# A change to a kernel

A Trainium2 kernel in Tile for eight cores. Each change is traced through the code before it is run; then its result is given, and at the end why.

## The inputs

From the reference program:

~~~python
D_MODEL = 1024
BATCH = 1
SEQ = 1024
DEPTH = 2
N_A_LAYERS = DEPTH // 2
N_B_LAYERS = DEPTH - N_A_LAYERS
A_HEADS = 16
A_HEAD_DIM = D_MODEL // A_HEADS
A_QKV_WIDTH = 3 * A_HEADS * A_HEAD_DIM
Q_BLOCK = 128
B_GROUPS = ((128, 1), (512, 4), (2048, 16))
B_N_GROUPS = len(B_GROUPS)
B_HEADS_PER_GROUP = 8
B_HEAD_DIM = 64
B_WINDOW_STEPS = 128
B_Q_WIDTH = B_N_GROUPS * B_HEADS_PER_GROUP * B_HEAD_DIM
B_OUT_WIDTH = B_HEADS_PER_GROUP * B_HEAD_DIM
B_KV_WIDTH = 2 * B_Q_WIDTH
ALIBI_TOTAL_HEADS = B_N_GROUPS * B_HEADS_PER_GROUP
D_FF = 2816
CONV_WIDTH = 3
RMS_EPS = 1e-6
kernel_name = "yoco_fox_dilated_convffn_hybrid"
_drawn_inputs = setup_float32
def setup_float32(seed: int = 0) -> dict:
    key = jax.random.key(0)
    ks = jax.random.split(key, 16)
    f32 = jnp.float32
    def nrm(k, shape, fan_in):
        return jax.random.normal(k, shape, f32) * (fan_in ** -0.5)
    def gain(k, shape):
        return 1.0 + 0.05 * jax.random.normal(k, shape, f32)
    return {
        "x": jax.random.normal(ks[0], (BATCH, SEQ, D_MODEL), f32),
        "a_w_in": nrm(ks[1], (N_A_LAYERS, D_MODEL, A_QKV_WIDTH + A_HEADS), D_MODEL),
        "a_b_f": 2.0 + 0.1 * jax.random.normal(ks[2], (N_A_LAYERS, A_HEADS), f32),
        "a_w_out": nrm(ks[3], (N_A_LAYERS, A_HEADS * A_HEAD_DIM, D_MODEL), A_HEADS * A_HEAD_DIM),
        "b_w_q": nrm(ks[4], (N_B_LAYERS, D_MODEL, B_Q_WIDTH), D_MODEL),
        "b_w_out": nrm(ks[5], (N_B_LAYERS, B_OUT_WIDTH, D_MODEL), B_OUT_WIDTH),
        "kv_norm_g": gain(ks[6], (D_MODEL,)),
        "w_kv": nrm(ks[7], (D_MODEL, B_KV_WIDTH), D_MODEL),
        "mix_norm_g": gain(ks[8], (DEPTH, D_MODEL)),
        "ffn_norm_g": gain(ks[9], (DEPTH, D_MODEL)),
        "ffn_w_up": nrm(ks[10], (DEPTH, D_MODEL, 2 * D_FF), D_MODEL),
        "ffn_conv_w": nrm(ks[11], (DEPTH, CONV_WIDTH, 2 * D_FF), CONV_WIDTH),
        "ffn_conv_b": 0.02 * jax.random.normal(ks[12], (DEPTH, 2 * D_FF), f32),
        "ffn_w_down": nrm(ks[13], (DEPTH, D_FF, D_MODEL), D_FF),
        "final_norm_g": gain(ks[14], (D_MODEL,)),
    }
def setup_float32(seed=0):
    import zlib
    import numpy as np
    out = dict(_drawn_inputs(seed))
    spreads = {}
    factors = {'kv_norm_g': 3.212, 'ffn_conv_b': 2.865}
    for name, (base, spread) in spreads.items():
        noise = np.random.default_rng([zlib.crc32(name.encode()), seed]).standard_normal(out[name].shape)
        drawn = base * np.exp(spread * noise) if base else spread * noise
        out[name] = __import__('jax').numpy.asarray(drawn.astype(out[name].dtype))
    for name, factor in factors.items():
        out[name] = (out[name] * factor).astype(out[name].dtype)
    return out
def setup_inputs():
    return {k: jnp.asarray(v).astype(jnp.bfloat16) for k, v in setup_float32(0).items()}
~~~

## The kernel

This version passes the check below. Parts that the changes do not touch are left out, as marked.

~~~python
import numpy as np
import ml_dtypes
import concourse.bass as bass
import concourse.tile as tile
from concourse import mybir
RG = [list(range(8))]
BF = mybir.dt.bfloat16
F32 = mybir.dt.float32
ACT = mybir.ActivationFunctionType
ALU = mybir.AluOpType
AX = mybir.AxisListType
NEG = -1e30
LOG = None
def input_shard_spec():
    return {}
def _split3(v):
    v = v.astype(np.float32)
    hi = v.astype(ml_dtypes.bfloat16)
    r = v - hi.astype(np.float32)
    mid = r.astype(ml_dtypes.bfloat16)
    lo = (r - mid.astype(np.float32)).astype(ml_dtypes.bfloat16)
    return hi, mid, lo
# ... lines 23 to 55 left out
def kernel(tc, ins, outs):
    nc = tc.nc
    out = outs[0]
    mm = nc.tensor.matmul
    V, S, G = nc.vector, nc.scalar, nc.gpsimd
    ident_d = nc.inline_tensor(np.eye(128, dtype=np.float32).astype(ml_dtypes.bfloat16), name="ident_c")
    tri = np.tril(np.ones((128, 128), np.float32)).T
    f32c = np.concatenate(
        [-tri, -np.ones((128, 128), np.float32),
         (np.arange(128)[:, None] % 64 == np.arange(128)[None, :] % 64).astype(np.float32) / 1024.0], axis=1)
    f32c_d = nc.inline_tensor(np.ascontiguousarray(f32c), name="f32_c")
    cm_d = nc.inline_tensor(
        np.where(np.tril(np.ones((128, 128))) > 0, 0.0, NEG).astype(ml_dtypes.bfloat16), name="cmask_c")
    alibi_d = nc.inline_tensor(_alibi_table(), name="alibi_c")
    mask_d = nc.inline_tensor(_mask_table(), name="mask_c")
    pid = nc.partition_id(engines=[mybir.EngineType.SP, mybir.EngineType.Activation])
    from contextlib import ExitStack
    with ExitStack() as es:
        es.enter_context(tc.manual_schedule(engines={mybir.EngineType.SP, mybir.EngineType.PE, mybir.EngineType.Activation, mybir.EngineType.DVE}))
        cp = es.enter_context(tc.sbuf_pool(name="consts", bufs=1))
        wp = es.enter_context(tc.sbuf_pool(name="wts", bufs=1))
        ap_ = es.enter_context(tc.sbuf_pool(name="acts", bufs=1))
        sp = es.enter_context(tc.sbuf_pool(name="small", bufs=4))
        pp = es.enter_context(tc.psum_pool(name="psum", bufs=1))
        S.preload_act_table_set("natural_log_exp_and_others")
        ident = cp.tile([128, 128], BF, name="ident")
        x_sb = [wp.tile([128, 1024], BF, name="x_in", tag="wd", bufs=8) for t in range(8)]
        w_in = wp.tile([128, 8, 386], BF, name="w_in", tag="wqkv")
        wi = ins["a_w_in"][0].rearrange("(k p) n -> p k n", p=128)
        def load_x(t):
            nc.sync.dma_start(out=x_sb[t][:], in_=ins["x"][0, 128 * t:128 * t + 128, :])
        load_x(0)
        nc.scalar.dma_start(out=ident[:], in_=ident_d[:, :])
        gains = cp.tile([128, 5, 8], BF, name="gains")
        nc.scalar.dma_start(out=gains[:, 0, :], in_=ins["mix_norm_g"][0].rearrange("(k p) -> p k", p=128))
        for t in range(1, 4):
            load_x(t)
        nc.sync.dma_start(out=w_in[:, :, 256:384], in_=wi[:, :, bass.ds(pid * 128 + 2048, 128)])
        nc.sync.dma_start(out=w_in[:, :, 384:386], in_=wi[:, :, bass.ds(pid * 2 + 3072, 2)])
        for j in range(2):
            nc.sync.dma_start(out=w_in[:, :, 128 * j:128 * j + 128], in_=wi[:, :, bass.ds(pid * 128 + 1024 * j, 128)])
        bft = cp.tile([128, 2], BF, name="bft")
        nc.sync.dma_start(out=bft[:], in_=ins["a_b_f"][0:1, bass.ds(pid * 2, 2)].to_broadcast([128, 2]))
        for t in range(4, 8):
            load_x(t)
        f32t = cp.tile([128, 3, 128], F32, name="f32t")
        nc.sync.dma_start(out=f32t[:], in_=f32c_d[:, :].rearrange("p (a b) -> p a b", a=3))
        ntri, nones, comb = f32t[:, 0, :], f32t[:, 1, :], f32t[:, 2, :]
        cmask = cp.tile([128, 128], BF, name="cmask")
        nc.sync.dma_start(out=cmask[:], in_=cm_d[:, :])
        for j, ap in ((1, ins["ffn_norm_g"][0]), (2, ins["kv_norm_g"]), (3, ins["mix_norm_g"][1]), (4, ins["ffn_norm_g"][1])):
            nc.sync.dma_start(out=gains[:, j, :], in_=(ap if j != 2 else ins["kv_norm_g"][:]).rearrange("(k p) -> p k", p=128))
        xr = [ap_.tile([128, 512], BF, name=f"xr{h}", tag="xr", bufs=2) for h in range(2)]
        for h in range(2):
            for dh in range(2):
                nc.sync.dma_start(out=xr[h][64 * dh:64 * dh + 64, :],
                                  in_=ins["x"][0, bass.ds(pid * 64 + 512 * h, 64), 512 * dh:512 * dh + 512])
        def load_ffn(l):
            cwb = sp.tile([128, 3, 2, 4], BF, name="cwb", tag="cwb", bufs=2)
            G.memset(cwb[:], 0.0)
            cws = ins["ffn_conv_w"][l].rearrange("t (w c) -> c w t", w=2)
            cbs = ins["ffn_conv_b"][l].rearrange("(w c) -> c w", w=2)
            for ct in range(3):
                n = 128 if ct < 2 else 96
                off = pid * 352 + 128 * ct
                for w in range(2):
                    nc.sync.dma_start(out=cwb[0:n, ct, w, 0:3], in_=cws[bass.ds(off, n), w, :])
                nc.sync.dma_start(out=cwb[0:n, ct, :, 3], in_=cbs[bass.ds(off, n), :])
            wu = wp.tile([128, 8, 704], BF, name=f"w_up{l}", tag="w_up", bufs=1)
            src = ins["ffn_w_up"][l].rearrange("(k p) n -> p k n", p=128)
            for w in range(2):
                load(wu[:, :, 352 * w:352 * w + 352], src[:, :, bass.ds(pid * 352 + 2816 * w, 352)])
            return wu, cwb
        loads = []
        def load(dst, src):
            d = nc.sync.dma_start(out=dst, in_=src)
            if len(loads) >= 2:
                tc.add_manual_dep(d.ins, loads[-2].ins.name,
                                  mybir.DependencyInfo(mybir.DependencyClass.Sync, mybir.DependencyReason.DATA), reason="pace")
            loads.append(d)
        w_outA = wp.tile([128, 8, 1024], BF, name="w_outA", tag="wo")
        for e in range(4):
            load(w_outA[:, 2 * e:2 * e + 2, :], ins["a_w_out"][0, 256 * e:256 * e + 256, :].rearrange("(k p) n -> p k n", p=128))
        mhalf = cp.tile([128, 1], F32, name="mhalf")
        V.memset(mhalf[:], -0.5)
        g32 = cp.tile([128, 5, 8], F32, name="g32")
        pre = cp.tile([128, 8, 2], F32, name="pre")
        V.memset(pre[:, 0, :], 0.0)
        lf = cp.tile([128, 8, 2], F32, name="lf")
        halo = cp.tile([128, 6, 2], BF, name="halo")
        dbl = [pp.tile([128, 1024], F32, name=f"dbl{j}") for j in range(2)]
        sgl = [pp.tile([128, 512], F32, name=f"sgl{j}") for j in range(4)]
        def pair(hd):
            return dbl[hd[1]]
        def bank(hd):
            return (dbl if hd[0] == "d" else sgl)[hd[1]][:, 0:512]
        HOP = 0.25
        free = {}
        ev = {}
# ... lines 155 to 157 left out
        gens = []
        def add(prio, gen, at=0.0):
            g = [prio, gen, at, None, None, 0.0]
            gens.append(g)
            advance(g, None)
        def advance(g, val):
            try:
                g[3] = g[1].send(val)
            except StopIteration:
                gens.remove(g)
# ... lines 168 to 195 left out
        def ready(g, e):
            return g[2] - HOP if e == g[4] and g[2] == g[5] else g[2]
        def run():
            while gens:
# ... lines 200 to 219 left out
                if LOG is not None:
                    LOG.append((start, c, e, g[0], g[1].__name__))
                g[2] = start + c + HOP
                g[4], g[5] = e, g[2]
                advance(g, e)
        def exch(h, dst, src, **pat):
            with tc.collective(replica_groups=RG, shared_outs=[dst], sems=1, stream=h) as cc:
                (recv,) = cc.sems
                inc = cc.remote_dma_broadcast_einops(dst, src, remote_sem=recv, **pat)
                cc.wait_inc(recv, inc, acquire=[dst])
        hT0 = [ap_.tile([128, 8, 512], BF, name="hT", tag="hT", bufs=3) for h in range(2)]
        Qa = [ap_.tile([70, 1024], BF, name=f"Qa{i}", tag="qk", bufs=6) for i in range(2)]
        Ka = [ap_.tile([70, 1024], BF, name=f"Ka{i}", tag="qk", bufs=6) for i in range(2)]
        VA = ap_.tile([128, 8, 128], BF, name="VA", tag="vv", bufs=1)
        for i in range(2):
            V.memset(Qa[i][64:67, :], 1.0)
        def g_norm(t):
            h = t // 4
            yield ("act", 1.05)
            junk = ap_.tile([128, 1024], BF, name="junk", tag="gs", bufs=2)
            ss = sp.tile([128, 1], F32, name="ss", tag=f"ss{t}", bufs=1)
            S.activation(junk[:], x_sb[t][:], ACT.Square, scale=1.0 / 32.0, accum_out=ss[:])
            yield ("dve", 0.07)
            rstd = sp.tile([128, 1], F32, name="rstd", tag=f"rstd{t}", bufs=1)
            V.tensor_scalar_add(ss[:], ss[:], 1e-6)
            yield ("pool", 0.55)
            G.tensor_tensor(rstd[:], ss[:], mhalf[:], ALU.pow)
            xh = yield ("get", "xn")
            ix = xh[1]
            yield ("dve", 0.4)
            xn = ap_.tile([128, 1024], BF, name="xn", tag=("fa0", "fa1", "gr")[ix], bufs=(1, 1, 2)[ix])
            V.tensor_scalar_mul(xn[:], x_sb[t][:], rstd[:])
            bk = yield ("get", "any")
            yield ("pe", 0.55)
            pt = bank(bk).bitcast(BF)
            for k in range(8):
                nc.tensor.transpose(pt[:, 128 * k:128 * k + 128], xn[:, 128 * k:128 * k + 128], ident[:])
            yield ("put", xh)
            e = yield ("any", 0.95, 0.62)
            dst = hT0[h][:, :, 128 * (t % 4):128 * (t % 4) + 128]
            (S.copy if e == "act" else V.tensor_copy)(dst, pt.rearrange("p (k s) -> p k s", k=8))
            yield ("put", bk)
            yield ("sig", ("hT0", t))
        def g_fold(a, b, name):
            yield ("dve", 0.6)
            V.tensor_mul(w_in[:, :, a:b], w_in[:, :, a:b], gains[:, 0, :].unsqueeze(2).to_broadcast([128, 8, b - a]))
            yield ("sig", name)
        def g_vg(h):
            hs = slice(512 * h, 512 * h + 512)
# ... lines 269 to 271 left out
            for t in range(4):
                yield ("ev", ("hT0", 4 * h + t))
                yield ("pe", 0.56)
                o = vz[:, 512 * (t // 2) + 130 * (t % 2):512 * (t // 2) + 130 * (t % 2) + 130]
                for k in range(8):
                    mm(o, hT0[h][:, k, 128 * t:128 * t + 128], w_in[:, k, 256:386], start=(k == 0), stop=(k == 7))
            vv = vz[:].rearrange("p (a b) -> p a b", a=2)[:, :, 0:260].rearrange("p a (t e) -> p a t e", t=2)
            yield ("dve", 0.2)
            z = sp.tile([128, 4, 2], F32, name="z", tag=f"z{h}", bufs=1)
            V.tensor_add(z[:].rearrange("p (a t) e -> p a t e", a=2), vv[:, :, :, 128:130], bft[:].unsqueeze(1).unsqueeze(1).to_broadcast([128, 2, 2, 2]))
            na = sp.tile([128, 4, 2], F32, name="na", tag=f"na{h}", bufs=1)
            V.scalar_tensor_tensor(na[:], z[:], -1.0, z[:], ALU.mult, ALU.min)
            yield ("act", 0.45)
            e = sp.tile([128, 4, 2], F32, name="e", tag=f"e{h}", bufs=1)
            S.activation(e[:], na[:], ACT.Exp)
            l1 = sp.tile([128, 4, 2], F32, name="l1", tag=f"l1{h}", bufs=1)
# ... lines 288 to 300 left out
            c3 = sp.tile([128, 8, 3], BF, name="c3", tag=f"c3{h}", bufs=1)
            r1 = sp.tile([128, 8], F32, name="r1", tag="r1")
            r2 = sp.tile([128, 8], F32, name="r2", tag="r2")
# ... lines 304 to 317 left out
        def g_qk(h, j):
            hs = slice(512 * h, 512 * h + 512)
            dst, sc = ((Qa, 0.125), (Ka, 1.0))[j]
            yield ("ev", f"fold{j}")
            for t in range(4):
                yield ("ev", ("hT0", 4 * h + t))
            bk = yield ("get", "any")
            p = bank(bk)
            for k in range(8):
                if k % 4 == 0:
                    yield ("pe", 1.06)
                mm(p, w_in[:, k, 128 * j:128 * j + 128], hT0[h][:, k, :], start=(k == 0), stop=(k == 7))
            yield ("act", 0.5)
            S.activation(dst[0][0:64, hs], p[0:64, :], ACT.Copy, scale=sc)
            yield ("dve", 0.6)
            V.tensor_scalar_mul(dst[1][0:64, hs], p[64:128, :], sc)
            yield ("put", bk)
            yield ("sig", ("qk", h, j))
        oT_send = [ap_.tile([128, 512], BF, name="oTs", tag="oTs", bufs=2) for h in range(2)]
        unitsA = [(h, 4 * h + q, i) for h in range(2) for q in range(4) for i in range(2)]
        left = {}
        def g_laneA(n):
            while unitsA:
# ... lines 341 to 359 left out
                nm = sp.tile([128, 1], F32, name="nm", tag=f"nm{n}", bufs=2)
# ... lines 361 to 363 left out
                P = ap_.tile([128, 1152], BF, name="P", tag=f"P{ph[1]}", bufs=1)
                l = sp.tile([128, 1], F32, name="l", tag=f"l{n}", bufs=2)
# ... lines 366 to 377 left out
                PT = ap_.tile([128, 1152], BF, name="PT", tag=f"PT{ph[1]}", bufs=1)
                (S.copy if e == "act" else V.tensor_copy)(PT[:, 0:nk], sb[:, 0:nk])
                rl = sp.tile([128, 1], F32, name="rl", tag=f"rl{n}", bufs=2)
# ... lines 381 to 387 left out
                osb = ap_.tile([128, 64], BF, name="osb", tag=f"osb{n}", bufs=1)
                S.activation(osb[:], o, ACT.Copy, scale=rl[:])
                yield ("pe", 0.07)
                ot = sb[64 * i:64 * i + 64, 256:384]
                nc.tensor.transpose(ot, osb[:], ident[:])
                yield ("dve", 0.13)
                V.tensor_copy(oT_send[h][64 * i:64 * i + 64, 128 * (q % 4):128 * (q % 4) + 128], ot)
                yield ("put", bk)
                left[h] = left.get(h, 8) - 1
                if left[h] == 0:
                    yield ("sig", ("attnA", h))
        def g_rstd(xo, bk, h):
            yield ("act", 0.62)
            junk = ap_.tile([128, 512], BF, name="junk2", tag="junk2", bufs=1)
            ss = sp.tile([128, 1], F32, name="ss2", tag=f"ss2{h}", bufs=2)
            S.activation(junk[:], xo[:], ACT.Square, accum_out=ss[:])
            yield ("pe", 0.25)
            tp = bank(bk)[:, 0:1]
            mm(tp, comb, ss[:], start=True, stop=True)
            yield ("dve", 0.08)
            ms = sp.tile([128, 1], F32, name="ms", tag=f"ms{h}", bufs=2)
            V.tensor_scalar_add(ms[:], tp, 1e-6)
            yield ("pool", 0.6)
            rstd = sp.tile([128, 1], F32, name="rstd2", tag=f"rstd2{h}", bufs=2)
            G.tensor_tensor(rstd[:], ms[:], mhalf[:], ALU.pow)
            return rstd
        def g_resid(bk, r):
            yield ("dve", 0.63)
            xo = ap_.tile([128, 512], F32, name="xo", tag="xo", bufs=3)
            V.tensor_add(xo[:], bank(bk), r[:])
            return xo
        def g_normgather(xo, bk, h, gi, natural):
            rstd = yield from g_rstd(xo, bk, h)
            yield ("dve", 0.4)
            xn = ap_.tile([128, 512], BF, name="xnr", tag=f"xnr{h}", bufs=1)
            V.tensor_scalar_mul(xn[:], xo[:], rstd[:])
            yield ("pe", 0.28)
            pt = bank(bk).bitcast(BF)
            for b in range(4):
                nc.tensor.transpose(pt[:, 128 * b:128 * b + 128], xn[:, 128 * b:128 * b + 128], ident[:])
            yield ("dve", 0.6 if gi is not None else 0.33)
            hm = ap_.tile([128, 8, 64], BF, name="hm", tag=f"hm{h}", bufs=1)
            hv = hm[:].rearrange("p (e b) s -> p b e s", e=2)
            pv = pt[:, 0:512].rearrange("p (b e s) -> p b e s", b=4, e=2)
            if gi is None:
                V.tensor_copy(hv, pv)
            else:
                gv = g32[:, gi, :].rearrange("p (e b) -> p b e", e=2).unsqueeze(3).to_broadcast([128, 4, 2, 64])
                V.tensor_mul(hv, pv, gv)
            yield ("put", bk)
            yield ("coll", 3.2)
            if natural:
                hT = ap_.tile([128, 8, 512], BF, name="hT", tag="hT", bufs=3)
                exch(h, hT[:].rearrange("p k (R s) -> p k R s", R=8), hm[:], repeat="R p k s -> S p k R s")
            else:
                hT = ap_.tile([128, 8, 8, 64], BF, name="hT", tag="hT", bufs=3)
                exch(h, hT[:], hm[:], repeat="R p k s -> S p R k s")
            yield ("lat", 1.6)
            return hT
        X, H, GR, W = {}, {}, {}, {}
        def g_mix(st, h, src, w_out, np_, res_, gi):
            yield ("ev", (("attnA", "attnB")[st], h))
            yield ("coll", 0.6)
            oa = ap_.tile([np_, 8, 64], BF, name="oa", tag="oa", bufs=2)
            exch(h, oa[:], src[h][:].rearrange("p (r s) -> p r s", r=8), rearrange="R p S s -> S p R s")
            yield ("lat", 1.6)
            if st == 1:
                yield ("ev", "w_outB")
            bk = yield ("get", "any")
            y = bank(bk)
            w = W[w_out]
            for R in range(8):
                if R % 4 == 0:
                    yield ("pe", 1.06)
                for e in range(2):
                    mm(y[64 * e:64 * e + 64, :], oa[:, R, :], w[0:np_, R, 512 * e:512 * e + 512], start=(R == 0), stop=(R == 7))
            X[2 * st, h] = yield from g_resid(bk, res_(h))
            yield ("sig", ("mixed", st, h))
            H[2 * st, h] = yield from g_normgather(X[2 * st, h], bk, h, gi, False)
            yield ("sig", ("hU", st, h))
        def g_up(l, h, ct, w, gs):
            n = 128 if ct < 2 else 96
            idx = ct * 2 + w
            yield ("ev", ("hU", l, h))
            yield ("ev", ("w_up", l))
            hT = H[2 * l, h]
            wu, cw = W["w_up", l]
            if h == 1:
                yield ("ev", ("z", l, 0, idx))
            ub = yield ("get", "ub")
            bk = yield ("get", "b")
            pw = bank(bk)[0:n, :]
            for k in range(8):
                if k % 4 == 0:
                    yield ("pe", 1.06)
                mm(pw, wu[:, k, 352 * w + 128 * ct:352 * w + 128 * ct + n], hT[:, :, k, :], start=(k == 0), stop=(k == 7))
            uh = yield ("get", "u")
            iu = uh[1]
            yield ("act", 0.5)
            u = ap_.tile([128, 514], BF, name="u", tag=f"u{iu}", bufs=1)
            if h == 0:
                G.memset(u[0:n, 0:2], 0.0)
            else:
                G.tensor_copy(u[0:n, 0:2], halo[0:n, idx, :])
            S.activation(u[0:n, 2:514], pw, ACT.Copy)
            if h == 0:
                G.tensor_copy(halo[0:n, idx, :], u[0:n, 512:514])
            yield ("act", 0.68)
            A2 = ap_.tile([128, 512], BF, name="A2", tag=f"A2{iu}", bufs=1)
# ... lines 497 to 500 left out
            A1 = ap_.tile([128, 512], BF, name="A1", tag=f"A1{iu}", bufs=1)
            V.tensor_scalar_mul(A1[0:n, :], u[0:n, 1:513], cw[0:n, ct, w, 1:2])
            yield ("dve", 0.27)
            A0 = ap_.tile([128, 512], BF, name="A0", tag=f"A0{iu}", bufs=1)
# ... lines 505 to 508 left out
            z = ap_.tile([128, 512], BF, name="zz", tag=f"z{idx}", bufs=1)
            V.tensor_add(z[0:n, :], A2[0:n, :], A1[0:n, :])
            yield ("put", uh)
            if w == 1:
# ... lines 513 to 515 left out
                th = ap_.tile([128, 512], BF, name="th", tag=f"th{it}", bufs=1)
# ... lines 517 to 530 left out
        def g_ffn(l, h, prio):
            yield ("ev", ("hU", l, h))
            gs = ap_.tile([128, 8, 3, 64], BF, name="gs", tag="gs", bufs=2)
            G.memset(gs[96:128, :, 2, :], 0.0)
            for ct in range(3):
                for w in (1, 0):
                    add(prio + 0.1 * ct + 0.05 * (1 - w), g_up(l, h, ct, w, gs))
            for ct in range(3):
                yield ("ev", ("g", l, h, ct))
            yield ("coll", 1.5)
            gr = ap_.tile([128, 8, 3, 64], BF, name="gr", tag="gr", bufs=2)
            exch(h, gr[:], gs[:], rearrange="R p S c s -> S p R c s")
            GR[l, h] = gr
            yield ("lat", 1.6)
            yield ("sig", ("gr", l, h))
        def g_down(l, h):
            yield ("ev", ("gr", l, h))
            yield ("ev", ("wd", l))
            gr, wd = GR[l, h], W["wd", l]
            bk = yield ("get", "any")
            y = bank(bk)
            for R in range(8):
                yield ("pe", 0.8)
                for ct in range(3):
                    n = 128 if ct < 2 else 96
                    for e in range(2):
                        mm(y[64 * e:64 * e + 64, :], gr[0:n, R, ct, :], wd[R][0:n, ct, 512 * e:512 * e + 512],
                           start=(R == 0 and ct == 0), stop=(R == 7 and ct == 2))
            yield ("sig", ("down", l, h))
            add(0, g_after_down(l, h, bk))
        def g_after_down(l, h, bk):
            yield ("ev", ("down", l, h))
            xo = yield from g_resid(bk, X[2 * l, h])
            X[2 * l + 1, h] = xo
            if l == 0:
                H[1, h] = yield from g_normgather(xo, bk, h, None, True)
                yield ("sig", ("hB", h))
                return
            rstd = yield from g_rstd(xo, bk, h)
            yield ("put", bk)
            yield ("dve", 0.67)
            fo = ap_.tile([128, 512], BF, name="fo", tag=f"xnr{h}", bufs=1)
            V.scalar_tensor_tensor(fo[:], xo[:], rstd[:], W["gfin"][:], ALU.mult, ALU.mult)
            fa = [ap_.tile([128, 8, 256], BF, name="fa", tag=f"fa{j}", bufs=1) for j in range(2)]
            yield ("coll", 3.2)
            with tc.collective(replica_groups=RG, shared_outs=[fa[0][:], fa[1][:]], sems=2, stream=h) as cc:
                incs = [cc.remote_dma_broadcast_einops(fa[j][:], fo[:, 256 * j:256 * j + 256], remote_sem=cc.sems[j], repeat="R p n -> S p R n") for j in range(2)]
                for j in range(2):
                    cc.wait_inc(cc.sems[j], incs[j], acquire=[fa[j][:]])
            for j in range(2):
                yield ("sp", 1.0)
                for e in range(2):
                    (nc.scalar if e == 1 and h == 1 else nc.sync).dma_start(
                        out=out[0, 512 * h:512 * h + 512, 512 * e + 256 * j:512 * e + 256 * j + 256].rearrange("(R j) n -> j R n", R=8),
                        in_=fa[j][64 * e:64 * e + 64, :, :])
        def g_projB(h, m):
            yield ("ev", ("hB", h))
            yield ("ev", "wB")
            hp = H[1, h][:].rearrange("p k (i r) -> p k r i", r=4)
            hs = slice(512 * h, 512 * h + 512)
            QB, KB, wB = W["QB"], W["KB"], W["wB"]
            dst = [QB[0], QB[1], QB[2], KB[0], KB[1], KB[2]]
            bk = yield ("get", "any")
            p = bank(bk)
            for k in range(8):
                if k % 4 == 0:
                    yield ("pe", 1.06)
                mm(p, wB[:, k, 128 * m:128 * m + 128], hp[:, k, :, :], start=(k == 0), stop=(k == 7))
            yield ("act", 0.5)
            S.activation(dst[2 * m][0:64, hs], p[0:64, :], ACT.Copy, scale=0.125 if m < 2 else 1.0)
            e = yield ("any", 0.5, 0.6)
            sc = 0.125 if m == 0 else 1.0
            if e == "act":
                S.activation(dst[2 * m + 1][0:64, hs], p[64:128, :], ACT.Copy, scale=sc)
            else:
                V.tensor_scalar_mul(dst[2 * m + 1][0:64, hs], p[64:128, :], sc)
            yield ("put", bk)
            yield ("sig", ("pB", h, m))
        def g_projV(h, r):
            yield ("ev", ("hB", h))
            yield ("ev", "wB")
            hT, wB, VB = H[1, h], W["wB"], W["VB"]
            hp = hT[:].rearrange("p k (i r) -> p k r i", r=4)
            bk = yield ("get", "any")
            yield ("pe", 0.8 if r < 4 else 0.3)
            p = bank(bk)
            n = 192 if r < 4 else 64
            for k in range(8):
                mm(p[:, 0:n], hp[:, k, r, :] if r < 4 else hT[:, k, 384:512], wB[:, k, 384:384 + n], start=(k == 0), stop=(k == 7))
            e = yield ("any", 0.23, 0.26)
            (S.copy if e == "act" else V.tensor_copy)(VB[:, 4 * h + r if r < 4 else 8, 0:n], p[:, 0:n])
            yield ("put", bk)
            if r == 4:
                yield ("ev", ("pB", 0, 1))
                yield ("dve", 0.2)
                V.tensor_copy(W["KH"][:].rearrange("p (i r) -> p r i", r=4), W["KB"][0][0:70, 0:512].rearrange("p (r i) -> p r i", r=4)[:, :, 96:128])
            yield ("sig", ("pV", h, r))
        oB_send = [ap_.tile([64, 512], BF, name="oBs", tag="oBs", bufs=2) for h in range(2)]
        unitsB = [(h, r) for h in range(2) for r in range(4)]
        def g_laneB(n):
            while unitsB:
# ... lines 632 to 661 left out
                mx = sp.tile([128, 4], F32, name="mx", tag=f"mx{n}", bufs=2)
# ... lines 663 to 673 left out
                nm = sp.tile([128, 1], F32, name="nmB", tag=f"nm{n}", bufs=2)
# ... lines 675 to 677 left out
                P = ap_.tile([128, 1152], BF, name="P", tag=f"P{ph[1]}", bufs=1)
                l = sp.tile([128, 2], F32, name="lB", tag=f"lB{n}", bufs=2)
# ... lines 680 to 694 left out
                PT = ap_.tile([128, 1152], BF, name="PT", tag=f"PT{tk[1]}", bufs=1)
# ... lines 696 to 706 left out
                rl = sp.tile([128, 1], F32, name="rlB", tag=f"rl{n}", bufs=2)
# ... lines 708 to 716 left out
                osb = ap_.tile([128, 64], BF, name="osb", tag=f"osb{n}", bufs=1)
# ... lines 718 to 727 left out
        def g_load():
            yield ("ev", ("hT0", 7))
            wd = []
            for l in range(2):
# ... lines 732 to 734 left out
                for R in range(8):
                    yield ("sp", 2.2)
                    c = wp.tile([128, 3, 1024], BF, name="wd", tag="wd", bufs=8)
# ... lines 738 to 743 left out
        def g_loadB():
# ... lines 745 to 749 left out
            wB = wp.tile([128, 8, 576], BF, name="wB", tag="wqkv")
# ... lines 751 to 759 left out
            masks = cp.tile([128, 29, 128], BF, name="masks")
            W["masks"] = masks
            load(masks[:], mask_d[:, :].rearrange("p (b n) -> p b n", b=29))
            W["gfin"] = cp.tile([128, 512], BF, name="gfin")
# ... lines 764 to 768 left out
            W["QB"] = [ap_.tile([70, 1024], BF, name=f"QB{g}", tag="qk", bufs=6) for g in range(3)]
            W["KB"] = [ap_.tile([70, 1024], BF, name=f"KB{g}", tag="qk", bufs=6) for g in range(3)]
# ... lines 771 to 773 left out
            W["VB"] = ap_.tile([128, 9, 192], BF, name="VB", tag="vv", bufs=1)
            W["KH"] = ap_.tile([70, 128], BF, name="KH", tag="KH", bufs=1)
# ... lines 776 to 778 left out
            wo = wp.tile([128, 8, 1024], BF, name="w_outB", tag="wo")
# ... lines 780 to 787 left out
        def g_foldB():
            yield ("ev", "wBl")
            yield ("ev", ("hU", 0, 1))
            wB = W["wB"]
            for k in range(8):
                yield ("dve", 0.12)
                V.tensor_scalar_mul(wB[:, k, 0:192], wB[:, k, 0:192], g32[:, 3, k:k + 1])
                yield ("dve", 0.17)
                V.tensor_scalar_mul(wB[:, k, 192:576], wB[:, k, 192:576], g32[:, 2, k:k + 1])
            yield ("ev", "wBl2")
            yield ("sig", "wB")
        W["woA"] = w_outA
        def g_cw(l, wu, cwb):
            yield ("lat", 12.0 if l == 1 else 35.0)
            yield ("dve", 0.15)
            cw = sp.tile([128, 3, 2, 4], F32, name="cw", tag="cw", bufs=2)
            V.tensor_scalar_mul(cw[:, :, 0, :], cwb[:, :, 0, :], 0.5)
            V.tensor_copy(cw[:, :, 1, :], cwb[:, :, 1, :])
            W["w_up", l] = (wu, cw)
            yield ("sig", ("w_up", l))
        add(8, g_cw(0, *load_ffn(0)))
        def g_g32():
            yield ("dve", 0.1)
            V.tensor_copy(g32[:, 1:5, :], gains[:, 1:5, :])
        for t in range(8):
            add(2, g_norm(t), at=(2.8 + 0.8 * t if t < 4 else 7.5 + 0.8 * t))
        add(3, g_fold(256, 386, "foldv"), at=7.5)
        add(3, g_fold(0, 128, "fold0"), at=9.0)
        add(3, g_fold(128, 256, "fold1"), at=10.5)
        add(9, g_g32(), at=25.0)
        for h in range(2):
            add(4 + 10 * h, g_vg(h))
            for j in range(2):
                add(5 + 10 * h, g_qk(h, j))
        for n in range(6):
            add(10, g_laneA(n))
        for n in range(4):
            add(10, g_laneB(n))
        for h in range(2):
            add(0, g_mix(0, h, oT_send, "woA", 128, lambda h: xr[h], 1))
            add(0, g_mix(1, h, oB_send, "woB", 64, lambda h: X[1, h], 4))
            for l in range(2):
                add(20 + h + 10 * l, g_ffn(l, h, 20 + h + 10 * l))
                add(24 + h + 10 * l, g_down(l, h))
            for m in (0, 2, 1):
                add(26 + h, g_projB(h, m))
            for r in range(5 if h == 0 else 4):
                add(26.5 + h, g_projV(h, r))
        add(50, g_load())
        add(50, g_loadB())
        add(40, g_foldB())
        run()
~~~

## The check

Each version is built for the chip and then run in the instruction-level simulator with its race detector on. The run must end, and the outputs must be finite and agree with the reference within bounds. A version can fail by a data race, a semaphore race, a deadlock, NaN or inf, wrong values, a read of memory that it has not written, or a refusal by the build. The simulator fills memory that was never written with NaN and refuses most reads of bytes that still belong to an earlier tile. Tile gives a tile its slot at its first write; tiles of one tag take their slots in the order in which the code first writes them, while other ready work may be reordered; a deadlock over slots is found when the kernel is built.

## Change 1, to the kernel above

~~~diff
--- before.py
+++ after.py
@@ -62,7 +62,8 @@
     tri = np.tril(np.ones((128, 128), np.float32)).T
     f32c = np.concatenate(
         [-tri, -np.ones((128, 128), np.float32),
-         (np.arange(128)[:, None] % 64 == np.arange(128)[None, :] % 64).astype(np.float32) / 1024.0], axis=1)
+         (np.arange(128)[:, None] % 64 == np.arange(128)[None, :] % 64).astype(np.float32) / 1024.0,
+         (np.arange(128)[:, None] % 64 == np.arange(64)[None, :]).astype(np.float32) / -1024.0], axis=1)
     f32c_d = nc.inline_tensor(np.ascontiguousarray(f32c), name="f32_c")
     cm_d = nc.inline_tensor(
         np.where(np.tril(np.ones((128, 128))) > 0, 0.0, NEG).astype(ml_dtypes.bfloat16), name="cmask_c")
@@ -98,9 +99,9 @@
         nc.sync.dma_start(out=bft[:], in_=ins["a_b_f"][0:1, bass.ds(pid * 2, 2)].to_broadcast([128, 2]))
         for t in range(4, 8):
             load_x(t)
-        f32t = cp.tile([128, 3, 128], F32, name="f32t")
-        nc.sync.dma_start(out=f32t[:], in_=f32c_d[:, :].rearrange("p (a b) -> p a b", a=3))
-        ntri, nones, comb = f32t[:, 0, :], f32t[:, 1, :], f32t[:, 2, :]
+        f32t = cp.tile([128, 448], F32, name="f32t")
+        nc.sync.dma_start(out=f32t[:], in_=f32c_d[:, :])
+        ntri, nones, comb, nmod = f32t[:, 0:128], f32t[:, 128:256], f32t[:, 256:384], f32t[:, 384:448]
         cmask = cp.tile([128, 128], BF, name="cmask")
         nc.sync.dma_start(out=cmask[:], in_=cm_d[:, :])
         for j, ap in ((1, ins["ffn_norm_g"][0]), (2, ins["kv_norm_g"]), (3, ins["mix_norm_g"][1]), (4, ins["ffn_norm_g"][1])):
@@ -136,7 +137,7 @@
         w_outA = wp.tile([128, 8, 1024], BF, name="w_outA", tag="wo")
         for e in range(4):
             load(w_outA[:, 2 * e:2 * e + 2, :], ins["a_w_out"][0, 256 * e:256 * e + 256, :].rearrange("(k p) n -> p k n", p=128))
-        mhalf = cp.tile([128, 1], F32, name="mhalf")
+        mhalf = cp.tile([128, 64], F32, name="mhalf")
         V.memset(mhalf[:], -0.5)
         g32 = cp.tile([128, 5, 8], F32, name="g32")
         pre = cp.tile([128, 8, 2], F32, name="pre")
@@ -227,7 +228,7 @@
                 (recv,) = cc.sems
                 inc = cc.remote_dma_broadcast_einops(dst, src, remote_sem=recv, **pat)
                 cc.wait_inc(recv, inc, acquire=[dst])
-        hT0 = [ap_.tile([128, 8, 512], BF, name="hT", tag="hT", bufs=3) for h in range(2)]
+        hT0 = [[ap_.tile([128, 4, 512], BF, name="hT", tag=f"hT{j}", bufs=3) for j in range(2)] for h in range(2)]
         Qa = [ap_.tile([70, 1024], BF, name=f"Qa{i}", tag="qk", bufs=6) for i in range(2)]
         Ka = [ap_.tile([70, 1024], BF, name=f"Ka{i}", tag="qk", bufs=6) for i in range(2)]
         VA = ap_.tile([128, 8, 128], BF, name="VA", tag="vv", bufs=1)
@@ -243,7 +244,7 @@
             rstd = sp.tile([128, 1], F32, name="rstd", tag=f"rstd{t}", bufs=1)
             V.tensor_scalar_add(ss[:], ss[:], 1e-6)
             yield ("pool", 0.55)
-            G.tensor_tensor(rstd[:], ss[:], mhalf[:], ALU.pow)
+            G.tensor_tensor(rstd[:], ss[:], mhalf[:, 0:1], ALU.pow)
             xh = yield ("get", "xn")
             ix = xh[1]
             yield ("dve", 0.4)
@@ -255,9 +256,10 @@
             for k in range(8):
                 nc.tensor.transpose(pt[:, 128 * k:128 * k + 128], xn[:, 128 * k:128 * k + 128], ident[:])
             yield ("put", xh)
-            e = yield ("any", 0.95, 0.62)
-            dst = hT0[h][:, :, 128 * (t % 4):128 * (t % 4) + 128]
-            (S.copy if e == "act" else V.tensor_copy)(dst, pt.rearrange("p (k s) -> p k s", k=8))
+            for j in range(2):
+                e = yield ("any", 0.5, 0.36)
+                dst = hT0[h][j][:, :, 128 * (t % 4):128 * (t % 4) + 128]
+                (S.copy if e == "act" else V.tensor_copy)(dst, pt[:, 512 * j:512 * j + 512].rearrange("p (k s) -> p k s", k=4))
             yield ("put", bk)
             yield ("sig", ("hT0", t))
         def g_fold(a, b, name):
@@ -274,7 +276,7 @@
                 yield ("pe", 0.56)
                 o = vz[:, 512 * (t // 2) + 130 * (t % 2):512 * (t // 2) + 130 * (t % 2) + 130]
                 for k in range(8):
-                    mm(o, hT0[h][:, k, 128 * t:128 * t + 128], w_in[:, k, 256:386], start=(k == 0), stop=(k == 7))
+                    mm(o, hT0[h][k // 4][:, k % 4, 128 * t:128 * t + 128], w_in[:, k, 256:386], start=(k == 0), stop=(k == 7))
             vv = vz[:].rearrange("p (a b) -> p a b", a=2)[:, :, 0:260].rearrange("p a (t e) -> p a t e", t=2)
             yield ("dve", 0.2)
             z = sp.tile([128, 4, 2], F32, name="z", tag=f"z{h}", bufs=1)
@@ -326,7 +328,7 @@
             for k in range(8):
                 if k % 4 == 0:
                     yield ("pe", 1.06)
-                mm(p, w_in[:, k, 128 * j:128 * j + 128], hT0[h][:, k, :], start=(k == 0), stop=(k == 7))
+                mm(p, w_in[:, k, 128 * j:128 * j + 128], hT0[h][k // 4][:, k % 4, :], start=(k == 0), stop=(k == 7))
             yield ("act", 0.5)
             S.activation(dst[0][0:64, hs], p[0:64, :], ACT.Copy, scale=sc)
             yield ("dve", 0.6)
@@ -396,56 +398,57 @@
                 left[h] = left.get(h, 8) - 1
                 if left[h] == 0:
                     yield ("sig", ("attnA", h))
-        def g_rstd(xo, bk, h):
-            yield ("act", 0.62)
-            junk = ap_.tile([128, 512], BF, name="junk2", tag="junk2", bufs=1)
-            ss = sp.tile([128, 1], F32, name="ss2", tag=f"ss2{h}", bufs=2)
-            S.activation(junk[:], xo[:], ACT.Square, accum_out=ss[:])
-            yield ("pe", 0.25)
-            tp = bank(bk)[:, 0:1]
-            mm(tp, comb, ss[:], start=True, stop=True)
-            yield ("dve", 0.08)
-            ms = sp.tile([128, 1], F32, name="ms", tag=f"ms{h}", bufs=2)
-            V.tensor_scalar_add(ms[:], tp, 1e-6)
-            yield ("pool", 0.6)
-            rstd = sp.tile([128, 1], F32, name="rstd2", tag=f"rstd2{h}", bufs=2)
-            G.tensor_tensor(rstd[:], ms[:], mhalf[:], ALU.pow)
-            return rstd
         def g_resid(bk, r):
             yield ("dve", 0.63)
             xo = ap_.tile([128, 512], F32, name="xo", tag="xo", bufs=3)
             V.tensor_add(xo[:], bank(bk), r[:])
             return xo
-        def g_normgather(xo, bk, h, gi, natural):
-            rstd = yield from g_rstd(xo, bk, h)
-            yield ("dve", 0.4)
-            xn = ap_.tile([128, 512], BF, name="xnr", tag=f"xnr{h}", bufs=1)
-            V.tensor_scalar_mul(xn[:], xo[:], rstd[:])
-            yield ("pe", 0.28)
-            pt = bank(bk).bitcast(BF)
-            for b in range(4):
-                nc.tensor.transpose(pt[:, 128 * b:128 * b + 128], xn[:, 128 * b:128 * b + 128], ident[:])
-            yield ("dve", 0.6 if gi is not None else 0.33)
+        def g_normgather(key, xo, bk, h, natural):
+            pt = bank(bk)[:, 256:512].bitcast(BF)
+            def g_transpose():
+                yield ("ev", ("xo", key))
+                yield ("dve", 0.35)
+                xb = ap_.tile([128, 512], BF, name="xb", tag=f"xnr{h}", bufs=1)
+                V.tensor_copy(xb[:], xo[:])
+                yield ("pe", 0.28)
+                for b in range(4):
+                    nc.tensor.transpose(pt[:, 128 * b:128 * b + 128], xb[:, 128 * b:128 * b + 128], ident[:])
+                yield ("sig", ("xT", key))
+            yield ("sig", ("xo", key))
+            add(0, g_transpose())
+            yield ("act", 0.62)
             hm = ap_.tile([128, 8, 64], BF, name="hm", tag=f"hm{h}", bufs=1)
-            hv = hm[:].rearrange("p (e b) s -> p b e s", e=2)
-            pv = pt[:, 0:512].rearrange("p (b e s) -> p b e s", b=4, e=2)
-            if gi is None:
-                V.tensor_copy(hv, pv)
-            else:
-                gv = g32[:, gi, :].rearrange("p (e b) -> p b e", e=2).unsqueeze(3).to_broadcast([128, 4, 2, 64])
-                V.tensor_mul(hv, pv, gv)
+            ss = sp.tile([128, 1], F32, name="ss2", tag=f"ss2{h}", bufs=2)
+            S.activation(hm[:].rearrange("p k s -> p (k s)"), xo[:], ACT.Square, accum_out=ss[:])
+            yield ("dve", 0.09)
+            sd = sp.tile([128, 64], F32, name="sd", tag=f"sd{h}", bufs=1)
+            V.tensor_scalar(sd[:], nmod, ss[:], -1e-6 / 128.0, ALU.mult, ALU.add)
+            yield ("pe", 0.25)
+            ms = bank(bk)[:, 0:64]
+            mm(ms, nones, sd[:], start=True, stop=True)
+            yield ("pool", 0.65)
+            rb = sp.tile([128, 64], F32, name="rb", tag=f"rb{h}", bufs=1)
+            G.tensor_tensor(rb[:], ms, mhalf[:], ALU.pow)
+            yield ("ev", ("xT", key))
+            pv = pt.rearrange("p (b e s) -> p b e s", b=4, e=2)
+            for e in range(2):
+                yield ("dve", 0.33)
+                V.tensor_mul(hm[:, 4 * e:4 * e + 4, :], pv[:, :, e, :], rb[:].unsqueeze(1).to_broadcast([128, 4, 64]))
             yield ("put", bk)
             yield ("coll", 3.2)
-            if natural:
-                hT = ap_.tile([128, 8, 512], BF, name="hT", tag="hT", bufs=3)
-                exch(h, hT[:].rearrange("p k (R s) -> p k R s", R=8), hm[:], repeat="R p k s -> S p k R s")
-            else:
-                hT = ap_.tile([128, 8, 8, 64], BF, name="hT", tag="hT", bufs=3)
-                exch(h, hT[:], hm[:], repeat="R p k s -> S p R k s")
-            yield ("lat", 1.6)
+            hT = [ap_.tile([128, 4, 512] if natural else [128, 8, 4, 64], BF, name="hT", tag=f"hT{j}", bufs=3) for j in range(2)]
+            with tc.collective(replica_groups=RG, shared_outs=[hT[0][:], hT[1][:]], sems=2, stream=h) as cc:
+                incs = []
+                for j in range(2):
+                    dst = hT[j][:].rearrange("p k (R s) -> p k R s", R=8) if natural else hT[j][:]
+                    pat = "R p k s -> S p k R s" if natural else "R p k s -> S p R k s"
+                    incs.append(cc.remote_dma_broadcast_einops(dst, hm[:, 4 * j:4 * j + 4, :], remote_sem=cc.sems[j], repeat=pat))
+                for j in range(2):
+                    cc.wait_inc(cc.sems[j], incs[j], acquire=[hT[j][:]])
+            yield ("lat", 0.4)
             return hT
         X, H, GR, W = {}, {}, {}, {}
-        def g_mix(st, h, src, w_out, np_, res_, gi):
+        def g_mix(st, h, src, w_out, np_, res_):
             yield ("ev", (("attnA", "attnB")[st], h))
             yield ("coll", 0.6)
             oa = ap_.tile([np_, 8, 64], BF, name="oa", tag="oa", bufs=2)
@@ -463,7 +466,7 @@
                     mm(y[64 * e:64 * e + 64, :], oa[:, R, :], w[0:np_, R, 512 * e:512 * e + 512], start=(R == 0), stop=(R == 7))
             X[2 * st, h] = yield from g_resid(bk, res_(h))
             yield ("sig", ("mixed", st, h))
-            H[2 * st, h] = yield from g_normgather(X[2 * st, h], bk, h, gi, False)
+            H[2 * st, h] = yield from g_normgather((st, h), X[2 * st, h], bk, h, False)
             yield ("sig", ("hU", st, h))
         def g_up(l, h, ct, w, gs):
             n = 128 if ct < 2 else 96
@@ -480,7 +483,7 @@
             for k in range(8):
                 if k % 4 == 0:
                     yield ("pe", 1.06)
-                mm(pw, wu[:, k, 352 * w + 128 * ct:352 * w + 128 * ct + n], hT[:, :, k, :], start=(k == 0), stop=(k == 7))
+                mm(pw, wu[:, k, 352 * w + 128 * ct:352 * w + 128 * ct + n], hT[k // 4][:, :, k % 4, :], start=(k == 0), stop=(k == 7))
             uh = yield ("get", "u")
             iu = uh[1]
             yield ("act", 0.5)
@@ -563,13 +566,23 @@
             xo = yield from g_resid(bk, X[2 * l, h])
             X[2 * l + 1, h] = xo
             if l == 0:
-                H[1, h] = yield from g_normgather(xo, bk, h, None, True)
+                H[1, h] = yield from g_normgather(("B", h), xo, bk, h, True)
                 yield ("sig", ("hB", h))
                 return
-            rstd = yield from g_rstd(xo, bk, h)
+            yield ("act", 0.62)
+            fo = ap_.tile([128, 512], BF, name="fo", tag=f"xnr{h}", bufs=1)
+            ss = sp.tile([128, 1], F32, name="ss2", tag=f"ss2{h}", bufs=2)
+            S.activation(fo[:], xo[:], ACT.Square, accum_out=ss[:])
+            yield ("dve", 0.08)
+            V.tensor_scalar_add(ss[:], ss[:], 1e-6 * 512.0)
+            yield ("pe", 0.25)
+            tp = bank(bk)[:, 0:1]
+            mm(tp, comb, ss[:], start=True, stop=True)
+            yield ("pool", 0.6)
+            rstd = sp.tile([128, 1], F32, name="rstd2", tag=f"rstd2{h}", bufs=2)
+            G.tensor_tensor(rstd[:], tp, mhalf[:, 0:1], ALU.pow)
             yield ("put", bk)
             yield ("dve", 0.67)
-            fo = ap_.tile([128, 512], BF, name="fo", tag=f"xnr{h}", bufs=1)
             V.scalar_tensor_tensor(fo[:], xo[:], rstd[:], W["gfin"][:], ALU.mult, ALU.mult)
             fa = [ap_.tile([128, 8, 256], BF, name="fa", tag=f"fa{j}", bufs=1) for j in range(2)]
             yield ("coll", 3.2)
@@ -586,7 +599,7 @@
         def g_projB(h, m):
             yield ("ev", ("hB", h))
             yield ("ev", "wB")
-            hp = H[1, h][:].rearrange("p k (i r) -> p k r i", r=4)
+            hp = [t[:].rearrange("p k (i r) -> p k r i", r=4) for t in H[1, h]]
             hs = slice(512 * h, 512 * h + 512)
             QB, KB, wB = W["QB"], W["KB"], W["wB"]
             dst = [QB[0], QB[1], QB[2], KB[0], KB[1], KB[2]]
@@ -595,7 +608,7 @@
             for k in range(8):
                 if k % 4 == 0:
                     yield ("pe", 1.06)
-                mm(p, wB[:, k, 128 * m:128 * m + 128], hp[:, k, :, :], start=(k == 0), stop=(k == 7))
+                mm(p, wB[:, k, 128 * m:128 * m + 128], hp[k // 4][:, k % 4, :, :], start=(k == 0), stop=(k == 7))
             yield ("act", 0.5)
             S.activation(dst[2 * m][0:64, hs], p[0:64, :], ACT.Copy, scale=0.125 if m < 2 else 1.0)
             e = yield ("any", 0.5, 0.6)
@@ -610,13 +623,13 @@
             yield ("ev", ("hB", h))
             yield ("ev", "wB")
             hT, wB, VB = H[1, h], W["wB"], W["VB"]
-            hp = hT[:].rearrange("p k (i r) -> p k r i", r=4)
+            hp = [t[:].rearrange("p k (i r) -> p k r i", r=4) for t in hT]
             bk = yield ("get", "any")
             yield ("pe", 0.8 if r < 4 else 0.3)
             p = bank(bk)
             n = 192 if r < 4 else 64
             for k in range(8):
-                mm(p[:, 0:n], hp[:, k, r, :] if r < 4 else hT[:, k, 384:512], wB[:, k, 384:384 + n], start=(k == 0), stop=(k == 7))
+                mm(p[:, 0:n], hp[k // 4][:, k % 4, r, :] if r < 4 else hT[k // 4][:, k % 4, 384:512], wB[:, k, 384:384 + n], start=(k == 0), stop=(k == 7))
             e = yield ("any", 0.23, 0.26)
             (S.copy if e == "act" else V.tensor_copy)(VB[:, 4 * h + r if r < 4 else 8, 0:n], p[:, 0:n])
             yield ("put", bk)
@@ -798,14 +811,19 @@
             yield ("sig", "wB")
         W["woA"] = w_outA
         def g_cw(l, wu, cwb):
-            yield ("lat", 12.0 if l == 1 else 35.0)
+            yield ("lat", 20.0 if l == 1 else 35.0)
             yield ("dve", 0.15)
             cw = sp.tile([128, 3, 2, 4], F32, name="cw", tag="cw", bufs=2)
             V.tensor_scalar_mul(cw[:, :, 0, :], cwb[:, :, 0, :], 0.5)
             V.tensor_copy(cw[:, :, 1, :], cwb[:, :, 1, :])
+            if l == 0:
+                yield ("ev", ("attnA", 0))
+            for k in range(8):
+                yield ("dve", 0.24)
+                V.tensor_scalar_mul(wu[:, k, :], wu[:, k, :], g32[:, 1 if l == 0 else 4, k:k + 1])
             W["w_up", l] = (wu, cw)
             yield ("sig", ("w_up", l))
-        add(8, g_cw(0, *load_ffn(0)))
+        add(30, g_cw(0, *load_ffn(0)))
         def g_g32():
             yield ("dve", 0.1)
             V.tensor_copy(g32[:, 1:5, :], gains[:, 1:5, :])
@@ -824,8 +842,8 @@
         for n in range(4):
             add(10, g_laneB(n))
         for h in range(2):
-            add(0, g_mix(0, h, oT_send, "woA", 128, lambda h: xr[h], 1))
-            add(0, g_mix(1, h, oB_send, "woB", 64, lambda h: X[1, h], 4))
+            add(0, g_mix(0, h, oT_send, "woA", 128, lambda h: xr[h]))
+            add(0, g_mix(1, h, oB_send, "woB", 64, lambda h: X[1, h]))
             for l in range(2):
                 add(20 + h + 10 * l, g_ffn(l, h, 20 + h + 10 * l))
                 add(24 + h + 10 * l, g_down(l, h))
~~~

### Trace

1. Hunks in order.
- `f32c` gains a fourth block, `nmod`, 64 columns of -1/1024 at p%64==n.
- `f32t` becomes [128, 448], sliced into `ntri`, `nones`, `comb`, `nmod`.
- `mhalf` widens from one column to 64.
- `hT0` becomes pairs of [128, 4, 512] tiles, tags `hT0` and `hT1`, bufs 3.
- `g_norm` uses `mhalf[:, 0:1]` and copies in two halves; `g_vg` and `g_qk` index `[k // 4][:, k % 4, ...]`.
- `g_rstd` goes. `g_normgather` is rewritten: child generator `g_transpose`, new `sd` and `rb` tiles, PSUM columns 0:64 and 256:512 of one bank, two semaphores per exchange.
- `g_mix` loses `gi`; `g_up`, `g_projB`, `g_projV` take half tiles.
- `g_after_down` inlines the final statistic.
- `g_cw` folds `g32` into `wu`; its priority becomes 30.

2. Constants. The concatenated width is 128 + 128 + 128 + 64 = 448, which equals the tile's width, and the DMA is a plain copy of [128, 448]. `f32t[:, 384:448]` is therefore the new block, written by that DMA before any read. `V.memset(mhalf[:], -0.5)` fills all 64 columns. Names and bytes agree.

3. Split `hT0`. In `g_norm`, `pt[:, 512 * j:512 * j + 512]` holds k = 4j to 4j+3, since the transpose for k writes columns 128k. For t=0, j=0 writes k 0..3 at tokens 0:128; for t=7, j=1 writes k 4..7 at tokens 384:512 of the h=1 pair. A read at k=5 takes `hT0[h][1][:, 1, ...]`, which is the same data. The signal `("hT0", t)` follows both copies. Each half tile is 4*512*2 = 4096 bytes, and two tags of three slots equal the old three slots of 8192. Space is unchanged here.

4. Do the halves keep slot order within a tag? Each pair is first written j=0 into tag `hT0` and j=1 into tag `hT1`, and both tags receive one tile per former `hT` tile. The rotation of each tag matches the old single one. The scheduler body `run` is left out, so its exact order is not reconstructed; the printed lines add no tile to either rotation.

5. New statistic: are the numbers right? `V.tensor_scalar(sd[:], nmod, ss[:], -1e-6 / 128.0, ALU.mult, ALU.add)` gives sd[p, n] = -(ss[p]/1024)·[p%64==n] - 1e-6/128. `mm(ms, nones, sd[:])` with `nones` = -1 everywhere gives, on every partition, (ss[n] + ss[n+64])/1024 + 128·1e-6/128. This is the mean square of token n plus 1e-6. The two partition halves carry the two feature halves of one token, so the value is correct, and it is replicated over all partitions as the transposed layout needs.

6. Layout of the product. The transpose of block b puts feature on the partition and (e s) in the columns. `pv[:, :, e, :]` is [128, 4, 64], multiplied by `rb` broadcast over b, into `hm[:, 4e:4e+4, :]`. The old view `(e b) s` put k = 4e + b, so the order is kept. Scaling after the transpose commutes, since `rb` depends on the token only. Square first writes junk into `hm`; the two multiplies overwrite all eight k.

7. PSUM sharing. `pt = bank(bk)[:, 256:512].bitcast(BF)` is 512 bf16 columns, bytes 1024:2048 of the bank; `ms` is bytes 0:256. Could the transposes or the `start=True` matmul destroy one another? Each clears `has_written` bits of the bank but not data, as the Trainium skill's PSUM page states, and neither accumulates further. Both are overwriting writes on PE at disjoint columns. Before them `V.tensor_add(xo[:], bank(bk), r[:])` reads the bank; `xb` and `ss` derive from `xo`, so both PE writes follow it. The values survive.

8. Which engine reads `ms`? The line is `G.tensor_tensor(rb[:], ms, mhalf[:], ALU.pow)`, with `G = nc.gpsimd`, and `ms = bank(bk)[:, 0:64]`. `bank` returns a slice of `dbl` or `sgl`, and both come from `pp.tile`, where `pp = tc.psum_pool(...)`. The first input is therefore a PSUM operand of a GpSimd instruction. The removed `g_rstd` had `V.tensor_scalar_add(ms[:], tp, 1e-6)`, which moved the matmul result into an SBUF tile `ms` before `G.tensor_tensor(rstd[:], ms[:], mhalf[:], ALU.pow)`. The new code has no such copy. The Trainium skill's PSUM page says that GpSimd has no read or write port on PSUM and that any GpSimd operation with a PSUM operand fails the back end's verifier. The call names its engine explicitly, so nothing reroutes it to VectorE. This is a refusal on every schedule.

9. Second site. In `g_after_down`, `tp = bank(bk)[:, 0:1]` and `G.tensor_tensor(rstd[:], tp, mhalf[:, 0:1], ALU.pow)` repeat the fault. The arithmetic there is fine: `ss` gains 512e-6 on each of two partitions, and `comb` gives 1024e-6/1024 = 1e-6. Here too the VectorE evacuation was dropped. By contrast `g_norm` stays legal: `ss`, `mhalf[:, 0:1]` and `rstd` are all SBUF.

10. Child generator. `("sig", ("xo", key))` precedes `add(0, g_transpose())`, whose first wait is that event; keys are `(st, h)` and `("B", h)`, four plus two distinct ones. The parent waits `("xT", key)` after `rb`, and the child signals after its four transposes. Nothing in the child waits for the parent's later steps, so no cycle shows.

11. Exchange. `sems=2`, one per half, with `incs[j]` waited on `cc.sems[j]` and `acquire=[hT[j][:]]`. Source `hm[:, 4j:4j+4, :]` is [128, 4, 64], matching both destination patterns. Each semaphore has a single kind of increment, so no wait is shared.

12. Gain fold. `g_cw` multiplies `wu[:, k, :]` by `g32[:, 1 or 4, k:k+1]` and signals `("w_up", l)` only after all eight k, which `g_up` waits on. `g32` is cast by `g_g32` at 25.0, and layer 0 folds after a latency of 35.0 and `("attnA", 0)`. For projection B the gains were already in `wB` through `g_foldB`, matching the old `gi` of None. Each gain is applied once.

13. Weighing. The numbers, layouts, waits and slots on the printed lines hold up. The two GpSimd `pow` instructions with PSUM inputs do not: they are illegal operands independent of scheduling, met at the build before any run. The forecast is that the build refuses the kernel at the `rb` line, or at its twin for `rstd`.

Verdict before the run: the build refuses it (chance of passing: 4 in 100).

### Result

The version was refused by the build.

~~~text
ValueError: I-861 (InstTensorTensor): ins[0], tensor 'sgl0_171', is in PSUM, which the Pool engine (nc.gpsimd) cannot read or write, and the compiler refuses it. Issue this instruction on nc.vector or nc.scalar, or give it a tensor in SBUF
~~~

## Trying a fix

Step 8 found this fault and step 9 its twin. InstTensorTensor I-861 is the `rb` power in `g_normgather`; `ins[0]`, tensor `sgl0_171`, is `ms`, a slice of one `sgl` bank. VectorE must first carry `ms`, and `tp` in `g_after_down`, into SBUF.

~~~diff
--- before.py
+++ after.py
@@ -427,7 +427,9 @@
             ms = bank(bk)[:, 0:64]
             mm(ms, nones, sd[:], start=True, stop=True)
+            yield ("dve", 0.19)
+            rb = sp.tile([128, 64], F32, name="rb", tag=f"rb{h}", bufs=1)
+            V.tensor_copy(rb[:], ms)
             yield ("pool", 0.65)
-            rb = sp.tile([128, 64], F32, name="rb", tag=f"rb{h}", bufs=1)
-            G.tensor_tensor(rb[:], ms, mhalf[:], ALU.pow)
+            G.tensor_tensor(rb[:], rb[:], mhalf[:], ALU.pow)
             yield ("ev", ("xT", key))
             pv = pt.rearrange("p (b e s) -> p b e s", b=4, e=2)
@@ -579,7 +581,9 @@
             tp = bank(bk)[:, 0:1]
             mm(tp, comb, ss[:], start=True, stop=True)
+            yield ("dve", 0.08)
+            rstd = sp.tile([128, 1], F32, name="rstd2", tag=f"rstd2{h}", bufs=2)
+            V.tensor_copy(rstd[:], tp)
             yield ("pool", 0.6)
-            rstd = sp.tile([128, 1], F32, name="rstd2", tag=f"rstd2{h}", bufs=2)
-            G.tensor_tensor(rstd[:], tp, mhalf[:, 0:1], ALU.pow)
+            G.tensor_tensor(rstd[:], rstd[:], mhalf[:, 0:1], ALU.pow)
             yield ("put", bk)
             yield ("dve", 0.67)
~~~

Both powers now read and write SBUF only, in place and element by element, and no tile is added. Each copy follows its matmul, whose input `sd` or `ss` comes from earlier DVE or ACT work, so it adds no circular wait. What the refusal may have hidden remains: the split exchanges, the fold into `wu` ahead of later DVE work, and the left-out scheduler. The printed waits speak for a pass. Chance of passing: 83 in 100.

The patched version passed the check.

The run confirms that both powers build and pass with SBUF operands; the patched version was not run on a chip. The try said that VectorE must carry the sums. That is stricter than the rule: ScalarE can read PSUM and write SBUF too. The patch cures the fault, and the two copies add an order of their own: their data, their place in VectorE's queue, and Tile's ordering of them with other engines' work on the same bank. It gives up the direct path from matmul to Pool, which no legal version can have, with one VectorE move more per statistic than change 1. In `g_after_down` the epsilon addition could instead have moved behind the matmul and served as that move. Neither hunk was tested alone.

## Why change 1 failed

The Trainium skill's PSUM page gives the rule that decides the case: GpSimd has no PSUM port, and an operation of it with a PSUM operand is refused. In the kernel before the change, `V.tensor_scalar_add(ms[:], tp, 1e-6)` in `g_rstd` kept to it, because it added epsilon and carried the sum into SBUF in one instruction. Moving epsilon ahead of the matmul took that instruction away.

On a chip. The build refuses this version, so no program exists and nothing reaches a chip.

The trace in hindsight. Steps 8 and 9 decided it, and both hold. The message names one instruction only. Step 9's twin rests on the same rule, and the patched version mends both sites in one run. The recounts hold: 448 constant columns, 4096 bytes per half tile, 128 times 1e-6/128 giving 1e-6, and 1024e-6/1024 giving 1e-6. The refusal itself said nothing about the exchange, the slots or the child generator; the patched version keeps those lines and passed. Step 4 rested partly on the left-out `run`.

To carry over. When a change adds a GpSimd operation or alters its operands, trace each input and output back to its pool: none may lie in PSUM. Where a matmul result feeds GpSimd, check that a VectorE or ScalarE instruction still carries it from PSUM into SBUF in between.
